# A change to a kernel

A Trainium2 kernel in Tile. Each change is traced through the code before it is run; then its result is given, and at the end why.

## The inputs

From the reference program:

~~~python
D_MODEL = 1024
BATCH = 1
SEQ = 512
DEPTH = 2
N_META = 16
D_MIX = 1024
FOURIER_HEADS = 4
FOURIER_HEAD_DIM = 64
D_FOURIER = FOURIER_HEADS * FOURIER_HEAD_DIM
POOL_WINDOWS = (2, 4, 8, 16)
N_POOL_GROUPS = 4
POOL_GROUP_DIM = 64
D_POOL = N_POOL_GROUPS * POOL_GROUP_DIM
MLA_HEADS = 4
QK_NOPE_DIM = 128
QK_ROPE_DIM = 64
V_HEAD_DIM = 128
D_ATTN = MLA_HEADS * V_HEAD_DIM
Q_LORA_RANK = 384
KV_LORA_RANK = 256
ROPE_THETA = 10000.0
QUERY_BLOCK = 128
NORM_EPS = 1e-6
IN_SIZES = (D_FOURIER, D_FOURIER, D_POOL, D_POOL, Q_LORA_RANK, KV_LORA_RANK, QK_ROPE_DIM, D_ATTN)
D_IN = 2 * D_FOURIER + 2 * D_POOL + Q_LORA_RANK + KV_LORA_RANK + QK_ROPE_DIM + D_ATTN
DEPTH_2 = 1
CHUNK = 64
N_MEM = 256
D_MIX_2 = D_MODEL
D_RNN = D_MIX_2 // 2
D_ATT = D_MIX_2 - D_RNN
N_RNN_BLOCKS = 8
RNN_BLOCK = D_RNN // N_RNN_BLOCKS
CONV_WIDTH = 4
RG_LRU_C = 8.0
N_ATT_HEADS = 8
ATT_HEAD_DIM = D_ATT // N_ATT_HEADS
LEFT_CHUNKS = 8
BAND = (LEFT_CHUNKS + 1) * CHUNK
REL_CLIP = 128
TOP_K = 2
def setup_inputs(seed=0):
    out = dict(first_inputs(seed))
    for name, value in second_inputs(seed + 1).items():
        if name != "x":
            out[name + "_2"] = value
    return out
def setup_inputs(seed=0):
    import zlib
    import numpy as np
    out = dict(_drawn_inputs(seed))
    spreads = {}
    factors = {'pool_scale': 3.003,
     'q_norm_w': 8.0,
     'kv_norm_w': 5.983,
     'rnn_ba_2': 4.992,
     'rnn_bx_2': 6.281,
     'gn_rnn_w_2': 2.768,
     'gn_att_w_2': 3.061,
     'ln2_w_2': 8.0,
     'mem_norm_w_2': 7.036,
     'router_group_b_2': 54.456,
     'router_expert_b_2': 39.752,
     'final_norm_w_2': 7.781,
     'ln3_w_2': 8.0}
    for name, (base, spread) in spreads.items():
        noise = np.random.default_rng([zlib.crc32(name.encode()), seed]).standard_normal(out[name].shape)
        drawn = base * np.exp(spread * noise) if base else spread * noise
        out[name] = jnp.asarray(drawn.astype(out[name].dtype))
    for name, factor in factors.items():
        out[name] = (out[name] * factor).astype(out[name].dtype)
    return out
~~~

## The kernel

This version passes the check below. Parts that the changes do not touch are left out, as marked.

~~~python
import math
from contextlib import ExitStack
from itertools import chain
import numpy as np
import concourse.bass as bass
import concourse.tile as tile
from concourse import mybir
F32 = mybir.dt.float32
F32R = mybir.dt.float32r
BF16 = mybir.dt.bfloat16
I32 = mybir.dt.int32
AF = mybir.ActivationFunctionType
OP = mybir.AluOpType
AX = mybir.AxisListType
PSUM = bass.MemoryType.PSUM
D = 1024
KT = D // 128
S = 512
NM = 16
L = S + NM
HL = L // 2
EPS = 1e-6
# ... lines 23 to 29 stand in the diff
    for name, k, depth in (("norm_w", 8, 2), ("q_norm_w", 3, 2), ("kv_norm_w", 2, 2), ("pool_scale", 2, 2),
                           ("final_norm_w", 8, 1), ("ln1_w_2", 8, 1), ("conv_w_2", 16, 1), ("conv_b_2", 4, 1),
                           ("rnn_ba_2", 4, 1), ("rnn_bx_2", 4, 1), ("rnn_lambda_2", 4, 1), ("gn_rnn_w_2", 4, 1),
                           ("gn_att_w_2", 4, 1), ("ln2_w_2", 8, 1), ("mem_norm_w_2", 8, 1), ("ln3_w_2", 8, 1),
                           ("final_norm_w_2", 8, 1)):
        for l in range(depth):
            _COLS[name, l] = (n, k)
            n += k
    return n
NCOL = _col_layout()
NSLAB = 59
NBIG = 3
WIN_ORDER = (0, 128, 256, 384, 1024, 1536, 512, 640, 768, 896, 1152, 1664, 1280, 1792, 1408, 1920)
NRING_A = 11
NRING_B = 3
PRE = range(7, 12)
ROOT = float(D) ** 0.5
# ... lines 47 to 50 left out
def _tables():
    parts = []
    n = 0
    def add(name, a):
        nonlocal n
        a = np.asarray(a, np.float32).reshape(128, -1)
        _TAB[name] = (n, a.shape[1])
        parts.append(a)
        n += a.shape[1]
    p = np.arange(128)
    add("ident", np.eye(128))
    add("tri", (p[:, None] < p[None, :]) - float(OFF) * np.eye(128))
# ... lines 63 to 80 left out
    for g, w in enumerate((2, 4, 8, 16)):
# ... lines 82 to 87 left out
def _dft():
    t = np.zeros((128, 5, L), np.float32)
    k = np.arange(264)
    for j, (t0, _) in enumerate(TK):
# ... lines 92 to 98 left out
NTAB = TABLES.shape[1]
DFT = _dft()
def body(ctx, tc, a, out, stop=None, dbg=None):
    nc = tc.nc
    mm = nc.tensor.matmul
    ACT = nc.scalar.activation
    V = nc.vector
    G = nc.gpsimd
    const = ctx.enter_context(tc.tile_pool(name="const", bufs=1))
    cr = ctx.enter_context(ExitStack())
    res = cr.enter_context(tc.tile_pool(name="res", bufs=1, side="right"))
    hT = res.tile([128, KT, L], F32, name="hT")
# ... lines 111 to 123 left out
    G.memset(mhalf, -0.5)
    ACT(mhalf[:, :1], mhalf[:, :1], AF.Copy)
    wps = cr.enter_context(ExitStack())
    wp = wraw = wps.enter_context(tc.tile_pool(name="wp", bufs=4, side="right"))
    def weights(K, segs):
        n = sum(x.shape[1] for _, x in segs)
        kc = 512 // n
        ws = []
        for k0 in range(0, K, kc):
# ... lines 133 to 135 left out
            for c0, x in segs:
                nc.sync.dma_start(rv[:, :, c0:c0 + x.shape[1]],
# ... lines 138 to 140 left out
            ACT(h, raw, AF.Copy)
            G.tensor_tensor(lo, raw, h.bitcast(F32), op=OP.subtract)
# ... lines 143 to 145 left out
    def mm3(ps, lh, ll, rh, rl, first, last):
        mm(ps, lh, rh, start=first, stop=False)
        mm(ps, lh, rl, start=False, stop=False)
        mm(ps, ll, rh, start=False, stop=last)
    cs = ctx.enter_context(ExitStack())
    sl = cs.enter_context(tc.tile_pool(name="sl", bufs=NSLAB))
    def slab(dt=F32, n=L):
        return sl.tile([128, L + 16], dt, name="slab")[:, :n]
    def split(x, h=None, lo=None, n=L):
        h = slab(F32R, n) if h is None else h
        lo = slab(F32R, n) if lo is None else lo
        ACT(h, x, AF.Copy)
        V.tensor_tensor(lo, x, h.bitcast(F32), op=OP.subtract)
        return h, lo
    def scaled_split(x, col, h=None, lo=None, n=L):
        h = slab(F32R, n) if h is None else h
        lo = slab(F32R, n) if lo is None else lo
        ACT(h, x, AF.Identity, scale=col)
        V.scalar_tensor_tensor(lo, x, col, h.bitcast(F32), op0=OP.mult, op1=OP.subtract)
        return h, lo
    def add_sq(acc, x, n=L, col=1.0, eng=None):
        sq = slab(n=n)
        ACT(sq, x, AF.Square, scale=col)
        if acc is not None:
            (eng or G).tensor_tensor(sq, acc, sq, op=OP.add)
        return sq
    with ExitStack() as c1:
        big = c1.enter_context(tc.tile_pool(name="big", bufs=NBIG))
        sm = c1.enter_context(tc.tile_pool(name="sm", bufs=4))
        tab1 = c1.enter_context(tc.tile_pool(name="tab1", bufs=1)).tile([128, NTAB - NT0], F32, name="tab1")
        pp = c1.enter_context(tc.tile_pool(name="pp", bufs=2, space=PSUM))
        pt_ = c1.enter_context(tc.tile_pool(name="pt", bufs=1, space=PSUM))
        p1_ = c1.enter_context(tc.tile_pool(name="p1", bufs=2, space=PSUM))
# ... lines 179 to 184 left out
        def rstd(acc, n, tiles):
# ... lines 186 to 188 left out
            for j, (t0, n_) in enumerate(tiles):
                n_ = n_ if w == 128 else w
                mm(p[:n_, j:j + 1], acc[:, t0:t0 + n_], ones[:, :1], start=True, stop=True)
            r = sm.tile([128, 8], F32, name="rs")
            if ragged:
                G.memset(r[:, nt - 1:nt], 1.0)
# ... lines 195 to 199 left out
            r2 = sm.tile([128, 8], F32, name="rstd")
            G.tensor_tensor(r2[:w, :nt], r[:w, :nt], mhalf[:w, :nt], op=OP.pow)
            return r2
        def bcast(r):
            p = ptt()
            for j in range(5):
                nc.tensor.transpose(p[:, j * 128:j * 128 + 106], r[:106, j:j + 1].to_broadcast([106, 128]),
# ... lines 207 to 214 left out
        def proj_g(w, X, evac, small=True, q0=0):
            K = len(X)
            n = (X[0][0].shape[1] - q0) // 2
            def run(p, hf):
                s = slice(q0 + hf * n, q0 + (hf + 1) * n)
                for k, (xh, xl) in enumerate(X):
                    mm3(p, w[k][0], w[k][1], xh[:, s], xl[:, s], k == 0, k == K - 1)
                    if k % 4 == 3 and k < K - 1:
                        yield
            if small:
                for hf in range(2):
                    p = p1t()[:, :n]
                    yield from run(p, hf)
                    evac(p, lambda t, hf=hf: t[:, hf * n:(hf + 1) * n])
                    yield
            else:
                p = ppt()
                for hf in range(2):
                    yield from run(p[:, hf, :n], hf)
                evac(p[:, :, :n], halves)
        def proj(w, X, evac, small=False, q0=0):
            for _ in proj_g(w, X, evac, small, q0):
                pass
        fillers = []
        def fill(n=1):
            while n > 0 and fillers:
# ... lines 241 to 243 left out
                except StopIteration:
                    fillers.pop(0)
        def rope(t, q0=0):
            u = slab(n=L - q0)
            for q in range(4):
                ACT(u[32 * q:32 * q + 32], t[32 * (q ^ 1):32 * (q ^ 1) + 32], AF.Copy)
# ... lines 250 to 253 left out
        def w_cols(l, c0):
            return weights(KT, [(0, a["w_in"][l][:, c0:c0 + 128])])
        def w_rows(l, m):
            return weights(KT, [(0, a["w_out"][l][:, 128 * m:128 * m + 128])])
        def layer(l, w0, X, acc, after):
# ... lines 259 to 269 left out
            def ahead(c0):
                i = todo.index(c0)
                for c in todo[i:i + 2]:
                    if c not in ready:
                        ready[c] = w_cols(l, c) if c is not None else weights(
                            KT, [(0, w_in[:, 1664:1728]), (64, w_in[:, 1664:1728])])
                return ready[c0]
            R = []
            def R1():
                if not R:
                    R.append(bcast(rstd(acc, D, TK)))
                return R[0]
            def inproj(c0, small=False, q0=0):
                t = slab(n=L - q0)
                proj(ahead(c0), X, lambda p, f: V.tensor_tensor(f(t), p, f(R1()[:, q0:]), op=OP.mult), small, q0)
                return t
            def gate_g(c0, t):
                g = slab(n=LQ)
                def evac(p, f):
                    V.tensor_tensor(f(g), p, f(R1()[:, q0:]), op=OP.mult)
                    ACT(f(t), f(g), AF.Tanh, scale=0.5)
                    V.scalar_tensor_tensor(f(t), f(t), 1.0, f(g), op0=OP.add, op1=OP.mult)
                yield from proj_g(ahead(c0), X, evac, q0=q0)
# ... lines 293 to 308 left out
            for k in range(2):
# ... lines 310 to 312 left out
                ACT(dhv[:106, 3 * k:3 * k + 3 - k], draw[:106, 1584 * k:2640 - 1056 * (1 - k)].rearrange(
                    "p (j k) -> p j k", k=L), AF.Copy)
# ... lines 315 to 339 left out
            for m in range(2):
                x = slab(n=L + 16)
                G.memset(x[:, :8], 0.0)
                G.memset(x[:, L + 8:], 0.0)
                proj(ahead(512 + 128 * m), X,
# ... lines 345 to 350 left out
            def a_gate(h):
                t = slab(n=LQ)
                sa[h] = t
                yield from gate_g(1728 + 128 * h, t)
                a_done[h] = True
            mix = [None] * 8
            def pool(m):
                zh, zl = split(pz[m])
                yield
                y = slab()
                for hf in range(2):
                    s = slice(q0 + hf * HQ, q0 + (hf + 1) * HQ)
                    p = p1t()[:, :HQ]
                    mm3(p, pwh[:, 128 * m:128 * m + 128], pwl[:, 128 * m:128 * m + 128], zh[:, s], zl[:, s], True, True)
                    ACT(y[:, s], p, AF.Identity, scale=C("pool_scale", l)[:, m:m + 1])
                    yield
                yf[2 + m] = y
            def fourier(m):
# ... lines 369 to 378 left out
                ACT(yb[:, :HL], p2[:, 1, :HL], AF.Copy)
# ... lines 380 to 385 left out
                yield
            def qk(h):
# ... lines 388 to 391 left out
                yield from proj_g(wq, Q, lambda p, f: split(p, f(qh), f(ql)))
                kf = slab()
                yield from proj_g(wk, KV, lambda p, f: V.tensor_tensor(f(kf), p, f(Rkv), op=OP.mult))
# ... lines 395 to 399 left out
            def scores(st8):
# ... lines 401 to 409 left out
                st = sm.tile([128, 4], F32, name="st")
# ... lines 411 to 413 left out
                ACT(halves(e)[:n], p[:n, :, :HL], AF.Exp, bias=st[:n, 1:2], scale=rqs[:n, i:i + 1],
                    accum_out=st[:n, 2:3])
# ... lines 416 to 577 left out
    with ExitStack() as c2:
        ca = c2.enter_context(ExitStack())
        pt_ = ca.enter_context(tc.tile_pool(name="pt2", bufs=2))
        sm = ca.enter_context(tc.tile_pool(name="sm2", bufs=4))
# ... lines 582 to 609 left out
        def proj_g(w, X, evac, n=S):
# ... lines 611 to 618 left out
        def run(g):
            for _ in g:
                pass
# ... lines 622 to 652 left out
        def tokens(w, X, nt, ps, c=512):
# ... lines 654 to 660 left out
        X = nrm.X
# ... lines 662 to 683 left out
        V.tensor_tensor(t4, ss2, r1, op=OP.mult)
        V.tensor_tensor(t4, t4, r1, op=OP.mult)
        r2 = rsqrt_cols(t4, D)
        r12 = sm.tile([128, 4], F32, name="r12", bufs=1)
        V.tensor_tensor(r12, r1, r2, op=OP.mult)
# ... lines 689 to 737 left out
        for m in range(4):
# ... lines 739 to 744 left out
            for j in range(1, 4):
                V.scalar_tensor_tensor(xc, xp[:, 1 + j:1 + j + S], cw[:, j:j + 1], xc, op0=OP.mult, op1=OP.add)
            xcs.append(xc)
        rn = {}
        m24 = md.tile([128, 4, S], F32, name="m24")
# ... lines 750 to 752 left out
        def rnn_gates(m):
# ... lines 754 to 757 left out
            xh, xl = split(xc, n=S)
            th = []
            for g in range(2):
                p = pm.tile([128, 512], F32, name="pm")
                c = slice(128 * m, 128 * m + 128)
                mm3(p, wax[g][0][:, c], wax[g][1][:, c], xh, xl, True, True)
                t = slab(n=S) if g else m24[:, m]
                ACT(t, p, AF.Tanh, scale=0.5, bias=hb[:, g, m:m + 1])
                th.append(t)
                yield
            at, it = th
            av = slab(n=S)
            ACT(av, at, AF.Exp, scale=nsp4[:, m:m + 1], bias=nsp4[:, m:m + 1])
            ACT(at, at, AF.Tanh, scale=psp4[:, m:m + 1], bias=psp4[:, m:m + 1])
            V.scalar_tensor_tensor(it, it, 1.0, xc, op0=OP.add, op1=OP.mult)
            a2 = slab(n=S)
            ACT(a2, av, AF.Square)
            V.scalar_tensor_tensor(at, a2, 1.0, at, op0=OP.add, op1=OP.mult)
            rn[m] = (av, at, it)
        def rnn_gelu(m):
            x = slab(n=S)
            yield from proj_g(win(512 + 128 * m), X, lambda p: V.tensor_tensor(x, p, R12, op=OP.mult))
            t = slab(n=S)
            ACT(t, x, AF.Square)
            V.tensor_scalar(t, t, 0.044715, 1.0, op0=OP.mult, op1=OP.add)
            V.tensor_tensor(t, t, x, op=OP.mult)
            ACT(t, t, AF.Tanh, scale=math.sqrt(2.0 / math.pi))
# ... lines 785 to 788 left out
        def rnn_scan():
            ACT(m24, m24, AF.Sqrt, scale=0.25)
            yield
            for m in range(4):
# ... lines 793 to 797 left out
                rn["acc"] = add_sq(rn.get("acc"), it, S)
                yield
        def rnn_norm():
            Rr = bcast(rsqrt_cols(tok_cols(rn["acc"]), 512))
            for m in range(4):
                V.scalar_tensor_tensor(yr[m], yr[m], C("gn_rnn_w_2")[:, m:m + 1], Rr, op0=OP.mult, op1=OP.mult)
                Y[m] = split(yr[m], n=S)
                yield
        PT = {}
        bias = {}
        def load_bias(h):
            b = slab(n=S)
            nc.sync.dma_start(b, a["bias"][h])
            G.memset(b[:64, S - 64:], -1e30)
            bias[h] = b
        def scores(h, i):
# ... lines 814 to 817 left out
            mm(p, q, kh[:, :n], start=True, stop=False)
            mm(p, q, kl[:, :n], start=False, stop=True)
            e = slab(n=n)
            st = sm.tile([128, 4], F32, name="st2")
            V.tensor_tensor_reduce(e, p, bias[h][:, S - n:], -1.0, 3e38, OP.add, OP.min, st[:, 0:1])
            ACT(e, e, AF.Exp, bias=st[:, 0:1], scale=-1.0, accum_out=st[:, 1:2])
            V.reciprocal(st[:, 2:3], st[:, 1:2])
            V.tensor_scalar(e, e, st[:, 2:3], None, op0=OP.mult)
# ... lines 826 to 836 left out
        def outputs(h):
# ... lines 838 to 844 left out
            if h % 2 == 0:
                yat[pr] = slab(n=S)
            r = slice(64 * (h % 2), 64 * (h % 2) + 64)
            ACT(yat[pr][r], p[r], AF.Copy)
        Xm, MK, MV = [], [], []
        wk = Ahead([(m, wcol(a["xk_w_2"][0], 128 * m)) for m in range(8)])
        wmv = Ahead([((g, k), wrow(a["xv_w_2"][0], k, 512 * g)) for g in range(2) for k in range(KT)])
        def mem_prep():
            for q, r in enumerate(mem_load()):
                for k in (2 * q, 2 * q + 1):
# ... lines 855 to 857 left out
                    yield
        def mem_k():
            for m in range(8):
                t = slab(n=256)
                yield from proj_g(wk(m), Xm, lambda p: V.tensor_tensor(t, p, Rm, op=OP.mult), n=256)
                u = slab(F32R, 512)
                MK.append(split(t, u[:, :256], u[:, 256:]))
        def mem_v():
            for g in range(2):
                ps = [pm.tile([128, 512], F32, name="pm") for _ in range(2)]
                yield from tokens(lambda k: wmv((g, k)), Xm, 2, ps)
# ... lines 869 to 873 left out
        rm = rsqrt_cols(tok_cols(macc, 2), D, 2)
        Rm = bcast(rm, 2)
        run(both(main, side, (2, 1)))
        fillers.extend([qk(2), both(qk(3), mem_prep(), (1, 1)), mem_k(), both(mem_v(), rnn_norm(), (2, 1))])
        for k in range(KT):
            ACT(x2(k), x2(k), AF.Identity, scale=C("final_norm_w")[:, k:k + 1])
            G.tensor_tensor(x2(k), x2(k), R1, op=OP.mult)
        prev = None
        for h in range(8):
# ... lines 883 to 886 left out
            for i in range(4):
                e = scores(h, i)
                fill(int(STEPS_2[h][i]))
                if prev is not None:
# ... lines 891 to 905 left out
        for m in range(4):
            V.scalar_tensor_tensor(ya[m], ya[m], C("gn_att_w_2")[:, m:m + 1], Ra, op0=OP.mult, op1=OP.mult)
            Y[4 + m] = split(ya[m], n=S)
        nrm = Norm(C("ln2_w_2"), S)
        for m in range(8):
            run(outs[m] if m < 2 else proj_g(wo(m), Y, lambda p: V.tensor_tensor(x2(m), x2(m), p, op=OP.add)))
# ... lines 912 to 917 left out
        op_ = cr.enter_context(tc.tile_pool(name="op", bufs=16, side="right"))
        wp = cr.enter_context(tc.tile_pool(name="wp4", bufs=4, side="right"))
        wraw = cr.enter_context(tc.tile_pool(name="wraw4", bufs=4, side="right"))
        sm = cs.enter_context(tc.tile_pool(name="sm4", bufs=4))
        X = nrm.X
# ... lines 923 to 925 left out
        def q_head(h):
            ts = []
            for m in (2 * h, 2 * h + 1):
                qh, ql = slab(F32R, S), slab(F32R, S)
                yield from proj_g(wq(m), X, lambda p: split(p, qh, ql))
                ts.append((qh, ql))
            Qx[h] = ts
        def xscores(h, i):
# ... lines 934 to 939 left out
            st = sm.tile([128, 4], F32, name="st2")
            V.tensor_reduce(st[:, 3:4], p, axis=AX.X, op=OP.max)
            V.tensor_scalar(st[:, 0:1], st[:, 3:4], r3s[:, i:i + 1], -1.0, op0=OP.mult, op1=OP.mult)
            e = slab(n=256)
            ACT(e, p, AF.Exp, bias=st[:, 0:1], scale=r3s[:, i:i + 1], accum_out=st[:, 1:2])
            V.reciprocal(st[:, 2:3], st[:, 1:2])
            V.tensor_scalar(e, e, st[:, 2:3], None, op0=OP.mult)
# ... lines 947 to 956 left out
        def xoutputs(h):
            for m in (2 * h, 2 * h + 1):
# ... lines 959 to 966 left out
                O[m] = split(p, op_.tile([128, S], F32R, name="o"), op_.tile([128, S], F32R, name="o"))
        run(q_head(0))
        r3 = rsqrt_cols(tok_cols(nrm.acc[0]), D)
        r3s = sm.tile([128, 4], F32, name="r3s", bufs=1)
        V.tensor_scalar(r3s, r3, 1.0 / 16, None, op0=OP.mult)
        prev = None
        for h in range(4):
            if h < 3:
                fillers.append(q_head(h + 1))
            for i in range(4):
                e = xscores(h, i)
                fill(2)
                if prev is not None:
# ... lines 980 to 987 left out
        ring_a = xpool.enter_context(tc.tile_pool(name="ring_a", bufs=1))
        xp_ = xpool.enter_context(tc.tile_pool(name="xp", bufs=1))
        xh = xp_.tile([128, 4, D], F32R, name="xh")
        xl = xp_.tile([128, 4, D], F32R, name="xl")
        sm = xpool.enter_context(tc.tile_pool(name="sm3", bufs=1))
        rp = c2.enter_context(tc.tile_pool(name="rp", bufs=2))
        ln3 = sm.tile([128, KT], F32, name="ln3")
        nc.sync.dma_start(ln3, a["ln3_w_2"][0].rearrange("(p k) -> p k", k=KT))
        rb = sm.tile([128, 40], F32, name="rb")
# ... lines 997 to 1001 left out
        for pr in range(1, NE // 2):
            steps += [("g", pr), ("d", pr - 1), ("u", pr)]
        steps.append(("d", NE // 2 - 1))
        ring = []
        for q, pr in steps:
            src, kk = parts[q]
            ring += [((q, e, hf), src[e].rearrange("(p k) f -> p k f", k=kk)[:, kk // 2 * hf:kk // 2 * (hf + 1)], kk // 2)
                     for hf in range(2) for e in (2 * pr, 2 * pr + 1)]
        PARTS = {6: [np.s_[:, :2], np.s_[:, 2:]], 4: [np.s_[:, :2], np.s_[:, 2:]],
                 2: [np.s_[:, :2], np.s_[:, 2:]]}
        for t in range(len(ring) - 4, len(ring)):
            q, e, hf = ring[t][0]
            ring[t] = ring[t][0], ed[e].rearrange("(p k) f -> p k f", k=4)[:, :, 512 * hf:512 * hf + 512], 4
        NRING = NRING_A + NRING_B
        rpools = [ring_a] * NRING_A
        cpre = ctx.enter_context(ExitStack())
        def load(n, first=False):
            todo = [t for t in range(len(ring)) if ring[t][0] not in RT and (t in PRE) == first]
            for t in todo[:n]:
                key, src, kk = ring[t]
                if t in PRE:
                    w = cpre.enter_context(tc.tile_pool(name=f"pre{t}", bufs=1)).tile([128, 2048], F32, name="pre")
# ... lines 1024 to 1027 left out
                if left not in PARTS:
                    nc.sync.dma_start(RT[key], src)
                elif t % 2:
                    for s in PARTS[left]:
                        for key, src, _ in ring[t - 1:t + 1]:
                            nc.sync.dma_start(RT[key][s], src[s])
# ... lines 1034 to 1039 left out
        wr = rp.tile([128, KT, 40], F32, name="wr", bufs=1)
        nc.sync.dma_start(wr, a["wr"].rearrange("p (k n) -> p k n", k=KT))
        V.tensor_tensor(wr, wr, C("ln3_w_2")[:, :, None].to_broadcast([128, KT, 40]), op=OP.mult)
        pl = po_.tile([128, 512], F32, name="po")
        zr = rp.tile([128, 164], F32, name="zr", bufs=1)
        V.memset(zr, 0.0)
        mm(pl[:, :164], zr[:, :128], zr, start=True, stop=False)
        sqs = rp.tile([128, S], F32, name="sqs", bufs=1)
        def router(m):
            sq = sqs if m == 0 else rp.tile([128, S], F32, name="sq4")
            ACT(sq, x2(m), AF.Square)
            if 0 < m < KT - 1:
                G.tensor_tensor(sqs, sqs, sq, op=OP.add)
            for j in range(4):
                mm(pl[:, 40 * j:40 * j + 40], x2(m)[:, 128 * j:128 * j + 128], wr[:, m], start=False, stop=False)
            return sq
        def tokens_first(m, late=False):
# ... lines 1057 to 1059 left out
            hv, lv = [t.rearrange("p j (k q) -> p j q k", k=8)[:, :, 16 * m:16 * m + 16] for t in (xh, xl)]
            xv = p.rearrange("p (j q k) -> p j q k", j=4, k=8)
            ACT(hv, xv, AF.Copy)
            if late:
                t = rp.tile([128, 512], F32, name="sq4")
                ACT(t, p, AF.Copy)
                xv = t.rearrange("p (j q k) -> p j q k", j=4, k=8)
            return (G if late else V).tensor_tensor(lv, xv, hv.bitcast(F32), op=OP.subtract)
        for m in range(8):
            run(proj_g(wx(m), O, lambda p: V.tensor_tensor(x2(m), x2(m), p, op=OP.add)))
# ... lines 1070 to 1072 left out
            if 1 < m < KT - 1:
# ... lines 1074 to 1076 left out
        for z, t in enumerate((sqs, sq7)):
            for j in range(4):
                last = mm(pl[:, 160 + j:161 + j], t[:, 128 * j:128 * j + 128], ones[:, :1], start=False,
                          stop=z == 1 and j == 3)
        r4 = sm.tile([128, 4], F32, name="r4")
        V.tensor_scalar(r4, pl[:, 160:164], 1.0 / D, EPS, op0=OP.mult, op1=OP.add)
        G.tensor_tensor(r4, r4, mhalf[:, :4], op=OP.pow)
        with tc.issue_after(last.ins):
            tokens_first(5, True)
            tokens_first(6, True)
        lg = sm.tile([128, 4, 40], F32, name="lg")
        for j in range(4):
            V.scalar_tensor_tensor(lg[:, j], pl[:, 40 * j:40 * j + 40], r4[:, j:j + 1], rb, op0=OP.mult, op1=OP.add)
        with tc.issue_after(last.ins):
# ... lines 1091 to 1094 left out
    cr.close()
    wx_ = ctx.enter_context(tc.tile_pool(name="wx", bufs=1))
    rpools += [ctx.enter_context(tc.tile_pool(name=f"ring_b{n}", bufs=1)) for n in range(NRING_B)]
    load(1)
    wk_ = ctx.enter_context(tc.tile_pool(name="wk", bufs=1))
    pg = ctx.enter_context(tc.tile_pool(name="pg", bufs=1, space=PSUM))
    pt_ = ctx.enter_context(tc.tile_pool(name="pt3", bufs=2, space=PSUM))
    def ptt(dt=F32):
        return pt_.tile([128, 512], dt, name="pt3")
    def W(q, e, k, c=0, n=512):
        if q != "d":
            return RT[q, e, k // 4][:, k % 4]
        if e >= NE - 2:
            return RT[q, e, c // 512][:, k, c % 512:c % 512 + n]
        return RT[q, e, k // 2][:, k % 2, c:c + n]
    def run(g):
# ... lines 1111 to 1151 stand in the diff
        def wide(t):
            return t[:, :, None].to_broadcast([128, 20, 8])
        lgv = lg.rearrange("p j (g e) -> p (j g) e", e=8)
        mx = [ti([20], f"mx{c}") for c in range(2)]
        eq = [ti([20, 8], f"eq{c}") for c in range(2)]
        oc = ti([20, 8], "oc")
        nth = ti([20, 8], "nth")
        oh2 = ro.tile([128, 2, 4, 32], F32, name="oh")
        oh = [oh2[:, c].rearrange("p j (g e) -> p j g e", g=4) for c in range(2)]
        def five(t):
            return t.rearrange("p (j g) e -> p j g e", g=5)
        within = ti([20, 8], "within")
        V.memset(within, 1.0)
        V.memset(within[:, :, :1], 0.0)
        def flat(t):
            return t.rearrange("p a b -> p (a b)")
        def maxima(x, c):
            V.tensor_reduce(mx[c], x, axis=AX.X, op=OP.max)
            V.tensor_tensor(eq[c], x, wide(mx[c]), op=OP.is_equal)
            V.tensor_tensor_scan(flat(nth), flat(within), flat(eq[c]), 0.0, op0=OP.mult, op1=OP.add)
        maxima(lgv, 0)
        V.scalar_tensor_tensor(oc, nth, 1.0, eq[0], op0=OP.is_equal, op1=OP.mult)
# ... lines 1174 to 1176 left out
        V.tensor_tensor(oh[0], five(oc)[:, :, 1:], goh[:, :, :, None].to_broadcast([128, 4, 4, 8]), op=OP.mult)
        maxima(x, 1)
        V.tensor_tensor(oh[1], five(eq[1])[:, :, 1:], goh[:, :, :, None].to_broadcast([128, 4, 4, 8]), op=OP.mult)
        V.scalar_tensor_tensor(oh[1], five(nth)[:, :, 1:], 1.0, oh[1], op0=OP.is_equal, op1=OP.mult)
        oh = [oh2[:, c] for c in range(2)]
        Mb = ti([4, 32], "Mb", BF16)
        V.tensor_tensor(Mb, oh[0], oh[1], op=OP.add)
        trib = ti([128], "trib", BF16)
        oneb = ti([128], "oneb", BF16)
        ACT(trib, T("tri"), AF.Copy)
        ACT(oneb, ones, AF.Copy)
        identb = sm.tile([128, 128], BF16, name="identb")
        V.tensor_copy(identb, ident)
        pp_ = pg.tile([128, 512], F32, name="pgb")
        for j in range(4):
            for i in range(j + 1):
                mm(pp_[:, 32 * j:32 * j + 32], trib if i == j else oneb, Mb[:, i], start=i == 0, stop=i == j)
        for i in range(4):
            mm(pp_[:, 128:160], oneb, Mb[:, i], start=i == 0, stop=i == 3)
        pv_ = pp_[:, :128].rearrange("p (j e) -> p j e", j=4)
        posx = sm.tile([128, 4, 32], F32, name="posx")
        with tc.issue_after(select(0, pv_).ins):
            V.tensor_copy(posx, pv_)
# ... lines 1200 to 1205 left out
            V.tensor_reduce(pm2[0], pr, axis=AX.X, op=OP.add)
# ... lines 1207 to 1212 left out
            for c, t in enumerate(pv5):
                V.tensor_tensor(pe[:, c], t[:, :, 1:], goh, op=OP.mult)
            V.tensor_reduce(p12, pe, axis=AX.X, op=OP.add)
# ... lines 1216 to 1219 left out
            cw = sm.tile([128, 2, 4], F32, name="cw")
            V.tensor_tensor(cw, p12, den[:, None, :].to_broadcast([128, 2, 4]), op=OP.mult)
            wt = ti([4, 32], "wt")
            t2 = ro.tile([128, 4, 32], F32, name="t2")
            V.tensor_tensor(wt, oh[0], cw[:, 0, :, None].to_broadcast([128, 4, 32]), op=OP.mult)
            V.tensor_tensor(t2, oh[1], cw[:, 1, :, None].to_broadcast([128, 4, 32]), op=OP.mult)
            V.tensor_tensor(wt, wt, t2, op=OP.add)
            aux = sm.tile([128, 4, 16, 9], BF16, name="aux")
            wv = wt.rearrange("p j (q e) -> p j q e", e=2)
            for q in range(3):
                aw = aux[:, :, :, q:6:3]
                last = V.tensor_copy(aw, wv)
                if q < 2:
                    V.tensor_tensor(wv, wv, aw, op=OP.subtract)
        with tc.issue_after(split7.ins):
            rr = ti([4], "rr")
            G.tensor_copy(rr, r4)
            for q in range(3):
                G.tensor_copy(aux[:, :, :, 6 + q], rr[:, :, None].to_broadcast([128, 4, 16]))
                if q < 2:
# ... lines 1240 to 1273 stand in the diff
    def scratch(pr, name):
# ... lines 1275 to 1281 stand in the diff
        if q == "d" and pr == 0:
# ... lines 1283 to 1294 stand in the diff
            for f in after.get(k, ()):
                f()
        return p
    def silu(pr, g):
        s_ = scratch(pr, "sg")
        ACT(s_, g, AF.Silu, scale=SC[pr][1][:, 1:2])
        return s_
    def combine(pr, u, s_):
        h = scratch(pr, "hh")
        V.scalar_tensor_tensor(h.rearrange("p (k f) -> p k f", k=4), u.rearrange("p (f k) -> p k f", k=4),
# ... lines 1305 to 1313 stand in the diff
        ACT(t, p, AF.Copy)
        yield
        pw = ptt()
        for i in range(4):
            mm(pw[:, :9], sb[i], aux[:, i, pr], start=i == 0, stop=i == 3)
        w = wk_.tile([128, 2], F32, name="wcol", bufs=4)
        for z in range(2):
            V.tensor_reduce(w[64 * z:64 * z + 64, 0:1], pw[64 * z:64 * z + 64, 3 * z:3 * z + 3], axis=AX.X, op=OP.add)
        V.tensor_reduce(w[:, 1:2], pw[:, 6:9], axis=AX.X, op=OP.add)
        SC[pr] = [t, w]
    def hidden(pr, h):
        p = ptt()
        for k in range(4):
            nc.tensor.transpose(p[:, 128 * k:128 * k + 128], h[:, 128 * k:128 * k + 128], ident)
        hT_ = scratch(pr, "sg").rearrange("p (k s) -> p k s", k=4)
        ACT(hT_, p.rearrange("p (k s) -> p k s", k=4), AF.Copy)
        return hT_
    def products(pr, hT_, ps, cols=((0, 512), (512, 512)), ks=range(4)):
        for k in ks:
            for c, n in cols:
                for z in range(2):
                    mm(ps[c // 512][64 * z:64 * z + 64, c % 512:c % 512 + n], hT_[:, k, 64 * z:64 * z + 64],
                       W("d", 2 * pr + z, k, c, n), start=k == 0, stop=k == 3)
            if k % 2 and len(cols) == 2:
                refill("d", pr, k // 2)
    def weigh(ps, w, c, n=512, rows=128):
        yh, yl = [SC["wk2"].tile([128, 512], F32R, name=f"{t}{c // 512}", bufs=2)[:rows, :n] for t in ("yh", "yl")]
        p = ps[c // 512][:rows, c % 512:c % 512 + n]
        ACT(yh, p, AF.Identity, scale=w[:rows, 0:1])
        V.scalar_tensor_tensor(yl, p, w[:rows, 0:1], yh.bitcast(F32), op0=OP.mult, op1=OP.subtract)
        return c, n, yh, yl
    def accumulators():
        return [pg.tile([128, 512], F32, name=n) for n in ("pgy", "pgz")]
    def down(pr, hT_):
        ps = accumulators()
        products(pr, hT_, ps)
        if pr == 0:
            cpre.close()
            rpools.append(ctx.enter_context(tc.tile_pool(name="ring_c", bufs=1)))
            load(5)
            wk2 = SC["wk2"] = ctx.enter_context(tc.tile_pool(name="wk2", bufs=1))
            SC["xtok"] = wk2.tile([128, 4, D], F32, name="xtok")
            for i in range(4):
                xv, hv, lv = [t[:, i].rearrange(f, k=8) for t, f in
                              ((SC["xtok"], "p (q k) -> p k q"), (xh.bitcast(F32), "p (k q) -> p k q"),
                               (xl.bitcast(F32), "p (k q) -> p k q"))]
                G.tensor_tensor(xv, hv, lv, op=OP.add)
        SC[pr] += [weigh(ps, SC[pr][1], c) for c in (0, 512)]
    def scatter(*prs):
        for i in range(4):
            for parts in zip(*[SC[pr][2:] for pr in prs]):
                c, n = parts[0][:2]
                p = pg.tile([128, 512], F32, name="pgs", bufs=2)[:, :n]
                ys = [(SC[pr][0], y) for pr, part in zip(prs, parts) for y in part[2:]]
                for q, (t, y) in enumerate(ys):
                    mm(p, t[:, 128 * i:128 * i + 128], y, start=q == 0, stop=q == len(ys) - 1)
                x = SC["xtok"][:, i, c:c + n]
                V.tensor_tensor(x, x, p, op=OP.add)
                yield
        for pr in prs:
            del SC[pr][2:]
    def free(n):
        q = [q for q in range(NRING + 1) if q not in [slot(len(ring) - 1 - z) for z in range(4)]][n]
        return rpools[q].tile([128, 2048], F32, name=f"ring{q}")
    def overflow(n_ov):
        with tc.For_i(0, n_ov, 1) as bi:
            e = nc.sync.value_load(ids[:1, bass.ds(bi, 1)], min_val=0, max_val=NE - 1)
            wv = {}
            for nm, src, kk in (("g", eg, 8), ("u", eu, 8), ("d", ed, 4)):
                for hf in range(2):
                    v = free(len(wv)).rearrange("p (k f) -> p k f", k=kk // 2)
                    nc.sync.dma_start(v, src[bass.ds(e, 1)].rearrange("o (p k) f -> p (o k) f", k=kk)[:, kk // 2 * hf:kk // 2 * (hf + 1)])
                    wv[nm, hf] = v
            ws = free(7)
            sc = [ws[:, 256 * c:256 * c + 256].rearrange("p (i s) -> p i s", i=4) for c in range(2)]
            for c in range(2):
                V.tensor_tensor(sc[c], i64[:, None, :].to_broadcast([128, 4, 64]),
                                ov[:, c, :, None].to_broadcast([128, 4, 64]), op=OP.is_equal)
# ... lines 1392 to 1401 stand in the diff
                    mm(p[:64], x[:, k, :64], wv[nm, k // 4][:, k % 4], start=k == 0, stop=k == KT - 1)
            w = wk_.tile([128, 2], F32, name="wcol", bufs=4)
            pw = ptt()
            for c in range(2):
                for i in range(4):
                    mm(pw[:64, :1], sc[c][:, i], cw[:, c, i:i + 1], start=c == 0 and i == 0, stop=c == 1 and i == 3)
            for i in range(4):
                mm(pw[:64, 1:2], s_[:, i, 0].bitcast(F32), r4[:, i:i + 1], start=i == 0, stop=i == 3)
            V.tensor_copy(w[:64], pw[:64, :2])
            sg = ws[:, 512:1024]
            ACT(sg[:64], ps[0][:64], AF.Silu, scale=w[:64, 1:2])
            h = ws[:, 1024:1536]
            V.scalar_tensor_tensor(h[:64].rearrange("p (k f) -> p k f", k=4),
                                   ps[1][:64].rearrange("p (f k) -> p k f", k=4), w[:64, 1:2],
                                   sg[:64].rearrange("p (f k) -> p k f", k=4), op0=OP.mult, op1=OP.mult)
# ... lines 1417 to 1419 left out
            hT_ = SC["wk2"].tile([128, 512], F32, name="hh").rearrange("p (k s) -> p k s", k=4)
            ACT(hT_[:, :, :64], p[:, :256].rearrange("p (k s) -> p k s", k=4), AF.Copy)
            pT = ptt()
            for i in range(4):
                nc.tensor.transpose(pT[:64, 128 * i:128 * i + 128], s_[:, i, 0].bitcast(F32), ident)
            t = wk_.tile([128, 512], F32R, name="selT", bufs=4)
            ACT(t[:64], pT[:64], AF.Copy)
            ps = [pg.tile([128, 512], F32, name=n) for n in ("pga", "pgb")]
            SC["o"] = [t[:64], w]
            for c in range(2):
                for k in range(4):
                    mm(ps[c][:64], hT_[:, k, :64], wv["d", k // 2][:, k % 2, 512 * c:512 * c + 512], start=k == 0, stop=k == 3)
                SC["o"].append(weigh(ps, w, 512 * c, 512, 64))
            run(scatter("o"))
    NP = NE // 2
    n_ov = None
    with tc.manual_schedule(engines={mybir.EngineType.PE}):
        g0 = gather(0)
        for _ in range(2):
            next(g0)
        pga = up_products(0, "g", {3: [lambda: run(g0)], 7: [lambda: run(select_t(0))]})
        s_ = silu(0, pga)
# ... lines 1442 to 1448 stand in the diff
                    next(st)
                    if pr > 2:
                        run(scatter(pr - 3, pr - 2))
                    run(st)
                    return hidden(pr - 1, h)
                got = []
                pga = up_products(pr, "g", {3: [lambda: got.append(middle())]})
                hT_ = got[0]
# ... lines 1457 to 1475 stand in the diff
                        col = C("final_norm_w_2")[:, 4 * c + k:4 * c + k + 1]
                        nc.tensor.transpose(p[:, 128 * k:128 * k + 128], col.to_broadcast([128, 128]), ident)
                    ACT(fnw[:, 512 * c:512 * c + 512], p, AF.Copy, scale=ROOT)
        run(scatter(NP - 2))
    xtok = SC["xtok"]
    pr = NP - 1
    ps = accumulators()
    hT_ = hidden(pr, h)
    products(pr, hT_, ps, ((0, 512),))
    SC[pr].append(weigh(ps, SC[pr][1], 0))
    run(scatter(pr))
    products(pr, hT_, ps, ((512, 512),), (0, 1))
    overflow(n_ov)
# ... lines 1489 to 1497 stand in the diff
        x = xtok[:, i, :512]
        G.tensor_tensor(x, x, fnw[:, :512], op=OP.mult)
    for i in range(2):
        before(i)
    SC[pr].append(weigh(ps, SC[pr][1], 512))
    for i in range(2, 4):
        before(i)
    for i, _ in enumerate(scatter(pr)):
        square(i, 512, 4 + i)
        G.tensor_tensor(st[:, i:i + 1], st[:, 4 + i:5 + i], st[:, i:i + 1], op=OP.add)
        r = st[:, 8 + i:9 + i]
        G.tensor_tensor(r, st[:, i:i + 1], mhalf[:, :1], op=OP.pow)
        x = xtok[:, i, :512]
        ACT(x, x, AF.Copy, scale=r)
        x = xtok[:, i, 512:]
        V.scalar_tensor_tensor(x, x, r, fnw[:, 512:], op0=OP.mult, op1=OP.mult)
        nc.sync.dma_start(out[0, 128 * i:128 * i + 128], xtok[:, i])
_OUTS = [((1, 512, 1024), 'float32')]
def layout(inputs):
# ... lines 1517 to 1530 left out
    for i, n in enumerate(("fourier_w", "pool_w")):
# ... lines 1532 to 1537 left out
    for i, n in enumerate(("rnn_wa_2", "rnn_wx_2")):
# ... lines 1539 to 1544 left out
    wr = np.concatenate([f["router_group_w_2"][0], np.zeros((D, 4), np.float32)]
                        + [f["router_expert_w_2"][0, g] for g in range(4)], 1)
    arr["wr"] = np.ascontiguousarray(wr.reshape(KT, 128, 40).transpose(1, 0, 2)).reshape(128, KT * 40)
# ... lines 1548 to 1553 left out
def kernel(**inputs):
# ... lines 1555 to 1558 left out
    for name, x in layout(inputs).items():
        arrays[f"in_{name}_dram"] = x
        args[name] = nc.dram_tensor(f"in_{name}_dram", x.shape, mybir.dt.from_np(x.dtype), kind="ExternalInput").ap()
    out = nc.dram_tensor("out_0_dram", _OUTS[0][0], F32, kind="ExternalOutput").ap()
    with tile.TileContext(nc) as tc:
        with ExitStack() as ctx:
            body(ctx, tc, args, out)
    r = _run(nc, [arrays], core_ids=[0])
    return r.results[0]["out_0_dram"]
~~~

## The check

Each version is built for the chip and then run in the instruction-level simulator with its race detector on. The run must end, and the outputs must be finite and agree with the reference within bounds. A version can fail by a data race, a semaphore race, a deadlock, NaN or inf, wrong values, a read of memory that it has not written, or a refusal by the build. The simulator fills memory that was never written with NaN and refuses most reads of bytes that still belong to an earlier tile. Tile gives a tile its slot at its first write; tiles of one tag take their slots in the order in which the code first writes them, while other ready work may be reordered; a deadlock over slots is found when the kernel is built.

## Change 1, to the kernel above

~~~diff
--- before.py
+++ after.py
@@ -23,7 +23,10 @@
 DEPTH = 2
 TK = [(0, 106), (106, 106), (212, 106), (318, 104), (422, 106)]
 NE = 32
-CAP = 64
+CAP = 48
+OB = 64
+NOB = 20
+GE = 8
 _COLS = {}
 def _col_layout():
     n = 0
@@ -1111,41 +1114,45 @@
         for _ in g:
             pass
     i64 = T("iota64")
-    XT, SEL, SELB = {}, {}, {}
+    SEL = {}
+    xt = wx_.tile([128, KT, CAP * GE + 16], F32, name="xT")
+    G.memset(xt[:, :, CAP * GE:], 0.0)
+    selb = wk_.tile([128, 4, 4, 64], BF16, name="selb")
+    G.memset(selb[:, :, :, CAP:], 0.0)
     def select(b, places=None):
-        s_ = wk_.tile([128, 4, 4, 64], F32R, name="sel")
+        s_ = wk_.tile([128, 4 * GE * CAP], F32R, name="sel").rearrange("p (i e s) -> p i e s", i=4, e=GE)
         for i in range(4):
-            last = V.tensor_tensor(s_[:, i], i64[:, None, :].to_broadcast([128, 4, 64]),
-                                   (posx if places is None else places)[:, i, 4 * b:4 * b + 4, None].to_broadcast([128, 4, 64]), op=OP.is_equal)
-        sb = wk_.tile([128, 4, 4, 64], BF16, name="selb", bufs=1)
-        if b:
-            V.tensor_copy(sb, s_.bitcast(F32))
-        else:
-            ACT(sb, s_.bitcast(F32), AF.Copy)
-        SEL[b], SELB[b] = s_, sb
+            last = V.tensor_tensor(s_[:, i], i64[:, None, :CAP].to_broadcast([128, GE, CAP]),
+                                   (posx if places is None else places)[:, i, GE * b:GE * b + GE, None].to_broadcast(
+                                       [128, GE, CAP]), op=OP.is_equal)
+        SEL[b] = s_
+        select_b(b, 0)
         return last
-    def gather(b, n=4):
-        if b not in XT:
-            XT[b] = wx_.tile([128, KT, 256], F32, name="xT")
-        for k in range(0, KT, 2):
-            p = pg.tile([128, 512], F32, name="pgs", bufs=2)
-            for q in range(2):
-                for i in range(4):
-                    for z, h3 in enumerate((xh, xl)):
-                        mm(p[:, 256 * q:256 * q + 256], h3[:, i, 128 * (k + q):128 * (k + q) + 128],
-                           SEL[b][:, i].rearrange("p e s -> p (e s)"), start=i == 0 and z == 0, stop=i == 3 and z == 1)
-            for q in range(2):
-                pq = p[:, 256 * q:256 * q + 256]
-                if k % 4 and b:
-                    V.tensor_scalar(XT[b][:, k + q], pq, ln3[:, k + q:k + q + 1], None, op0=OP.mult)
-                else:
-                    ACT(XT[b][:, k + q], pq, AF.Identity, scale=ln3[:, k + q:k + q + 1])
-            yield
-    ro = ctx.enter_context(tc.tile_pool(name="ro", bufs=1))
+    def select_b(b, hf):
+        x = SEL[b].bitcast(F32)
+        for i in range(4):
+            if b or hf:
+                V.tensor_copy(selb[:, i, :, :CAP], x[:, i, 4 * hf:4 * hf + 4])
+            else:
+                ACT(selb[:, i, :, :CAP], x[:, i, 4 * hf:4 * hf + 4], AF.Copy)
+    def gather(b):
+        sl_ = [SEL[b][:, i].rearrange("p e s -> p (e s)") for i in range(4)]
+        n = sl_[0].shape[1]
+        for k in range(KT):
+            p = pg.tile([128, 512], F32, name="pgs", bufs=2)[:, :n]
+            for i in range(4):
+                for z, h3 in enumerate((xh, xl)):
+                    mm(p, h3[:, i, 128 * k:128 * k + 128], sl_[i], start=i == 0 and z == 0, stop=i == 3 and z == 1)
+            if k % 2 and b:
+                V.tensor_scalar(xt[:, k, :n], p, ln3[:, k:k + 1], None, op0=OP.mult)
+            else:
+                ACT(xt[:, k, :n], p, AF.Identity, scale=ln3[:, k:k + 1])
+            if k % 2:
+                yield
     load(len(PRE) - 1, True)
     load(NRING_B - 1)
     with ExitStack() as c3:
-        rp = c3.enter_context(tc.tile_pool(name="rp3", bufs=1))
+        rp = ro = c3.enter_context(tc.tile_pool(name="rp3", bufs=1))
         def ti(shape, name, dt=F32):
             return rp.tile([128] + shape, dt, name=name)
         i32c = T("iota32")
@@ -1240,34 +1247,33 @@
                     G.tensor_tensor(rr, rr, aux[:, :, 0, 6 + q], op=OP.subtract)
         with tc.issue_after(last.ins):
             cnt = ro.tile([128, 32], F32, name="cnt")
-            V.tensor_scalar(cnt, pp_[:, 128:160], 1.0 / CAP, None, op0=OP.mult)
-            nv = S // CAP - 1
+            V.tensor_scalar(cnt, pp_[:, 128:160], float(-CAP), 1.0 / OB, op0=OP.add, op1=OP.mult)
+            nv = -(-(S - CAP) // OB)
             more = ro.tile([128, 4, 32], F32, name="t2").bitcast(BF16).rearrange("p j e -> p (j e)")[:, :32 * nv].rearrange(
                 "p (e q) -> p e q", q=nv)
             V.tensor_tensor(more, cnt[:, :, None].to_broadcast([128, 32, nv]),
-                            i32c[:, None, 1:1 + nv].to_broadcast([128, 32, nv]), op=OP.is_gt)
+                            i32c[:, None, :nv].to_broadcast([128, 32, nv]), op=OP.is_gt)
             nov = ro.tile([128, 32], F32, name="nov")
             V.tensor_reduce(nov, more, axis=AX.X, op=OP.add)
             inc = ro.tile([128, 32], F32, name="inc")
             V.tensor_tensor_scan(inc, ones[:, :32], nov, 0.0, op0=OP.mult, op1=OP.add)
             base = ro.tile([128, 32], F32, name="base")
             V.tensor_tensor(base, inc, nov, op=OP.subtract)
-            V.tensor_scalar(base, base, float(CAP), float(-CAP), op0=OP.mult, op1=OP.add)
+            V.tensor_scalar(base, base, float(OB), float(-CAP), op0=OP.mult, op1=OP.add)
             t2 = ro.tile([128, 4, 32], F32, name="t2")
             V.tensor_tensor(t2, posx, base[:, None, :].to_broadcast([128, 4, 32]), op=OP.add)
             V.scalar_tensor_tensor(t2, posx, float(CAP - OFF), t2, op0=OP.is_ge, op1=OP.mult)
             V.tensor_tensor(oh2, oh2, t2[:, None].to_broadcast([128, 2, 4, 32]), op=OP.mult)
             ov = sm.tile([128, 2, 4], F32, name="ov")
             V.tensor_reduce(ov, oh2, axis=AX.X, op=OP.add)
-            eb = ro.tile([128, 2, 4, 32], F32, name="oh").bitcast(BF16).rearrange("p c j (e z) -> p (c j z) e", z=4) if 0 else ro.tile(
-                [128, 2, 4, 32], F32, name="oh").bitcast(BF16).rearrange("p c j e -> p (c j) e").rearrange("p a (z e) -> p (a z) e", e=32)
-            V.tensor_tensor(eb, inc[:, None, :].to_broadcast([128, 16, 32]),
-                            i32c[:, :16, None].to_broadcast([128, 16, 32]), op=OP.is_le)
-            ebf = ro.tile([128, 17], F32, name="ebf")
-            V.tensor_copy(ebf[:, 16:], inc[:, 31:])
-            V.tensor_reduce(ebf[:, :16], eb, axis=AX.X, op=OP.add)
-            V.tensor_scalar(ebf[:, :16], ebf[:, :16], 31.0, None, op0=OP.min)
-            ids = sm.tile([128, 17], I32, name="ids")
+            eb = ro.tile([128, NOB, 32], BF16, name="eb")
+            V.tensor_tensor(eb, inc[:, None, :].to_broadcast([128, NOB, 32]),
+                            i32c[:, :NOB, None].to_broadcast([128, NOB, 32]), op=OP.is_le)
+            ebf = ro.tile([128, NOB + 1], F32, name="ebf")
+            V.tensor_copy(ebf[:, NOB:], inc[:, 31:])
+            V.tensor_reduce(ebf[:, :NOB], eb, axis=AX.X, op=OP.add)
+            V.tensor_scalar(ebf[:, :NOB], ebf[:, :NOB], 31.0, None, op0=OP.min)
+            ids = sm.tile([128, NOB + 1], I32, name="ids")
             V.tensor_copy(ids, ebf)
     SC = {}
     load(1, True)
@@ -1275,7 +1281,7 @@
         if pr:
             return SC["wk2"].tile([128, 512], F32, name=name)
         if "sel" not in SC:
-            SC["sel"] = wk_.tile([128, D], F32, name="sel")
+            SC["sel"] = wk_.tile([128, 4 * GE * CAP], F32, name="sel")[:, :D]
         return SC["sel"][:, :512] if name == "sg" else SC["sel"][:, 512:]
     place = {key: t for t, (key, _, _) in enumerate(ring)}
     def refill(q, pr, hf):
@@ -1283,12 +1289,12 @@
             return
         load(sum(place[q, e, hf] not in PRE for e in (2 * pr, 2 * pr + 1)))
     def up_products(pr, src, after=()):
-        b, q = pr // 2, 2 * (pr % 2)
+        q = 2 * pr % GE
         p = pg.tile([128, 512], F32, name="pga" if src == "g" else "pgb")
         after = dict(after)
         for k in range(KT):
             for z in range(2):
-                mm(p[64 * z:64 * z + 64], XT[b][:, k, 64 * (q + z):64 * (q + z) + 64], W(src, 2 * pr + z, k),
+                mm(p[64 * z:64 * z + 64], xt[:, k, CAP * (q + z):CAP * (q + z) + 64], W(src, 2 * pr + z, k),
                    start=k == 0, stop=k == KT - 1)
             if k % 4 == 3:
                 refill(src, pr, k // 4)
@@ -1305,9 +1311,9 @@
                                SC[pr][1][:, 1:2], s_.rearrange("p (f k) -> p k f", k=4), op0=OP.mult, op1=OP.mult)
         return h
     def select_t(pr):
-        b, q = pr // 2, 2 * (pr % 2)
+        q = 2 * pr % 4
         p = ptt(BF16)
-        sb = [SELB[b][:, i, q:q + 2].rearrange("p e s -> p (e s)") for i in range(4)]
+        sb = [selb[:, i, q:q + 2].rearrange("p e s -> p (e s)") for i in range(4)]
         for i in range(4):
             nc.tensor.transpose(p[:, 128 * i:128 * i + 128], sb[i], identb)
         t = wk_.tile([128, 512], F32R, name="selT", bufs=4)
@@ -1392,10 +1398,10 @@
             s_ = free(6)[:, :1024].bitcast(F32R).rearrange("p (i e s) -> p i e s", i=4, e=4)
             V.memset(s_.bitcast(F32), 0.0)
             V.tensor_tensor(s_[:, :, 0], sc[0], sc[1], op=OP.add)
-            V.tensor_scalar(ov, ov, float(-CAP), None, op0=OP.add)
+            V.tensor_scalar(ov, ov, float(-OB), None, op0=OP.add)
             SEL["o"] = s_
             run(gather("o"))
-            x = XT.pop("o")
+            x = xt
             ps = [pg.tile([128, 512], F32, name=n) for n in ("pga", "pgb")]
             for p, nm in zip(ps, "gu"):
                 for k in range(KT):
@@ -1442,7 +1448,6 @@
         h = combine(0, up_products(0, "u"), s_)
         hT_ = None
         for pr in range(1, NP):
-            b = pr // 2
             if pr % 2:
                 def middle():
                     st = select_t(pr)
@@ -1457,19 +1462,24 @@
             else:
                 st = select_t(pr)
                 next(st)
-                run(gather(b))
+                if 2 * pr % GE == 0:
+                    run(gather(2 * pr // GE))
                 run(st)
                 hT_ = hidden(pr - 1, h)
                 pga = up_products(pr, "g")
             down(pr - 1, hT_)
             s_ = silu(pr, pga)
-            if pr % 2 and b + 1 < NE // 4:
-                select(b + 1)
+            if pr % 2 and pr < NP - 1:
+                b, q = divmod(2 * pr + 2, GE)
+                if q:
+                    select_b(b, 1)
+                else:
+                    select(b)
             if pr == 4:
-                n_ov = nc.values_load(ids[:1, 16:17], min_val=0, max_val=16)
+                n_ov = nc.values_load(ids[:1, NOB:NOB + 1], min_val=0, max_val=NOB)
             h = combine(pr, up_products(pr, "u"), s_)
             if pr == NP - 2:
-                fnw = wk_.tile([128, D], F32, name="sel")
+                fnw = wk_.tile([128, 4 * GE * CAP], F32, name="sel")[:, :D]
                 for c in range(2):
                     p = ptt()
                     for k in range(4):
@@ -1489,9 +1499,9 @@
     products(pr, hT_, ps, ((512, 512),), (2, 3))
     st = sm.tile([128, 12], F32, name="stl")
     def square(i, c, m):
-        t = SC["wk2"].tile([128, 512], F32, name="hh") if i % 2 else wx_.tile([128, KT, 256], F32, name="xT")[:, :2].rearrange(
-            "p a b -> p (a b)")
-        ACT(t, xtok[:, i, c:c + 512], AF.Square, accum_out=st[:, m:m + 1])
+        t = SC["wk2"].tile([128, 512], F32, name="hh") if i % 2 else xt[:, :2, :256]
+        x = xtok[:, i, c:c + 512]
+        ACT(t, x if i % 2 else x.rearrange("p (a b) -> p a b", a=2), AF.Square, accum_out=st[:, m:m + 1])
     def before(i):
         square(i, 0, i)
         V.tensor_scalar(st[:, i:i + 1], st[:, i:i + 1], D * EPS, None, op0=OP.add)
~~~

### Trace

1. The hunks in order.
   - Constants: `CAP` goes from 64 to 48; `OB = 64`, `NOB = 20` and `GE = 8` are new.
   - `select`/`select_b`/`gather`: one `xt` `[128, 8, 400]` F32 and one `selb` `[128, 4, 4, 64]` BF16 replace the dictionaries. Tag `sel` grows to 1536 F32. `gather` uses PSUM tag `pgs` at 384 columns. `ro` becomes the same pool as `rp`.
   - Overflow counts: `nv`, `more`, `base`, a new tile `eb`, and `ebf` and `ids` of `NOB + 1` columns.
   - `scratch`: tag `sel`, 1536 wide, cut to `D`.
   - `up_products`: `q = 2 * pr % GE`, a 64-wide window at stride 48.
   - `select_t`: reads `selb` at `q = 2 * pr % 4`.
   - `overflow`: `ov` steps by `OB`; `x = xt`.
   - Main loop: gathers when `2 * pr % GE == 0`; `select_b(b, 1)` or `select(b)` after odd `pr`; the `fnw` shape changes.
   - `square`: scratch inside `xt`.

2. `xt` widths. At `pr = 0`, q is 0 and the windows are 0:64 and 48:112. At `pr = 3`, q is 6 and they are 288:352 and 336:400. `G.memset(xt[:, :, CAP * GE:], 0.0)` writes 384:400 and `gather` writes 0:384, so every column read is written. `next(g0)` twice fills k 0 to 3, and the hook at k = 3 fills k 4 to 7 before the matmul at k = 4. Closed.

3. Do rows 48 to 63 of an expert's block carry the next expert's tokens into the result? They hold finite products, but `G.memset(selb[:, :, :, CAP:], 0.0)` leaves zero selection columns there and `select_b` writes only `:CAP`. The rows of `selT` and the weights from `pw` are therefore 0, and the scatter adds 0. Closed.

4. Overflow arithmetic. `nv = -(-464 // 64)` is 8, and `more` needs 32*8 = 256 BF16, exactly the 128 F32 of tag `t2`. `(cnt - 48)/64 > q` for q from 0 counts ceil((cnt - 48)/64) blocks. With 1024 assignments and at least 49 for one block, at most 20 blocks arise, equal to `NOB`. `base` is 64 per earlier block minus 48, so the first overflowing rank lands at place 0 of its block, and `ov` steps by 64. `OFF` is defined in left-out lines; whether a non-overflow entry of 0 minus 64k could meet `iota64` at k of 16 or more cannot be decided here, and it would need 17 blocks.

5. `gather` operands. Moving width 384 stays under the 512 fp32 columns that the Trainium skill's PSUM page gives one bank. For `"o"`, n is 256 and only `:64` is read. `square` writes `xt[:, :2, :256]` from a matching `[128, 2, 256]` view. The operands are legal.

6. Space. `xt` grows by 4608 bytes and `sel` by 2048, while about 2.1 KB of `ro` leaves the long-lived set. `const` and other tiles are partly in left-out lines, so no exact total can be formed, and no finding rests on it.

7. Lifetime of `SEL[0]`, now read twice. `select(0, pv_)` writes a tile of tag `sel` and calls `select_b(0, 0)`, which copies experts 0 to 3 into `selb`. Experts 4 to 7 are copied later. At the end of trip `pr = 1`, `divmod(4, 8)` is (0, 4), so `select_b(0, 1)` runs `V.tensor_copy(selb[:, i, :, :CAP], x[:, i, 4:8])` with x = `SEL[0]`. The old code made its last reads of `SEL[0]` in `gather(0)` and the copy inside `select`.

8. Who takes tag `sel` in between? `s_ = silu(0, pga)` calls `scratch(0, "sg")`, which runs `SC["sel"] = wk_.tile([128, 4 * GE * CAP], F32, name="sel")`. Both tiles have the default tag `sel`. Pool `wk` is `bufs=1`, and neither call gives its own `bufs`. There is one slot. The first write of `SC["sel"]` is the Silu of `silu(0)`, and it needs the slot released by `SEL[0]`. A release depends on all accessors of the tile, and `select_b(0, 1)` is one of them. So `silu(0)` waits for `select_b(0, 1)`.

9. Can `select_b(0, 1)` be moved ahead of `silu(0)`? It is VectorE work, and other ready work may be reordered, so its position in the code alone is no obstacle. Its other dependency is on `selb`: it overwrites `[:, i, 0:4, :48]` of the single tile. `select_t(0)` reads `selb[:, i, 0:2]` and `select_t(1)` reads `selb[:, i, 2:4]`, both in transposes and in the `pw` matmuls. It must follow the PE work of `select_t(1)`.

10. When can the PE reach `select_t(1)`? PE is under `tc.manual_schedule(engines={mybir.EngineType.PE})`, so PE work keeps code order. For `pr = 1`, `middle` is the hook at k = 3 of `up_products(1, "g", ...)`, and its first action is `st = select_t(pr)`. The matmuls k = 0 to 3 of `up_products(1, "g")` therefore come first, and they write a new `pga` tile.

11. Slot of `pga`: `pg` is `bufs=1` and `pg.tile([128, 512], F32, name="pga" ...)` sets no other count. The `pga` of `pr = 0` is read by `ACT(s_, g, AF.Silu, ...)` in `silu(0)`. The first matmul of `up_products(1, "g")` must wait for that read.

12. The chain closes. `silu(0)` waits for the `sel` slot and so for `select_b(0, 1)`. That waits for the `select_t(1)` transposes, which follow the first `pga` matmul of `pr = 1`. That matmul waits for `silu(0)`. Is there a way out through a different first writer of `SC["sel"]`? `combine(0)` writes the other half, but it needs `s_` from `silu(0)` and tag `sel` still has one slot. Would dropping the PE order break the cycle? It might, but the printed `manual_schedule` covers the whole loop.

13. Later groups. For b of 1 to 3, `SC["sel"]` already exists and `scratch` uses `wk2` for `pr > 0`. `select(1)` runs at the end of `pr = 3` and `select_b(1, 1)` at the end of `pr = 5`, before `select(2)` takes the slot at `pr = 7`. `fnw` takes it at `pr = 14`, after `select_b(3, 1)` at `pr = 13`. Only the first group has an intervening user of the tag.

14. Weighing. The index, zero-padding and block-count changes hold. The fault met first, on every schedule that keeps PE order, is the slot cycle of step 12. It shows while the kernel is built, because scheduling finds no slot for the second `sel` tile. If the release were instead placed before the late read, the failure would be a read of bytes belonging to another tile, which is less likely given that a release depends on all accessors. The forecast is a deadlock over slots.

Verdict before the run: it deadlocks (chance of passing: 4 in 100).

### Result

The version deadlocked.

~~~text
DeadlockException: Deadlock detected!
Tile ring11_10906 (needed by I-10907, InstDMACopy from kernel.py::1032) is waiting for a slot of tag 'ring11' (without tag= or offset=, a tile's tag is its name) of pool 'ring_b0' (bufs=1); all of that tag's slots are held by ring11_10483.
Tile ring7_10867 (needed by I-10868, InstDMACopy from kernel.py::1032) is waiting for a slot of tag 'ring7' (without tag= or offset=, a tile's tag is its name) of pool 'ring_a' (bufs=1); all of that tag's slots are held by ring7_10398.
Tile ring8_10869 (needed by I-10870, InstDMACopy from kernel.py::1032) is waiting for a slot of tag 'ring8' (without tag= or offset=, a tile's tag is its name) of pool 'ring_a' (bufs=1); all of that tag's slots are held by ring8_10407.
Tile ring9_10871 (needed by I-10872, InstDMACopy from kernel.py::1032) is waiting for a slot of tag 'ring9' (without tag= or offset=, a tile's tag is its name) of pool 'ring_a' (bufs=1); all of that tag's slots are held by ring9_10409.
Tile ring10_10873 (needed by I-10874, InstDMACopy from kernel.py::1032) is waiting for a slot of tag 'ring10' (without tag= or offset=, a tile's tag is its name) of pool 'ring_a' (bufs=1); all of that tag's slots are held by ring10_10411.
Tile ring12_10908 (needed by I-10909, InstDMACopy from kernel.py::1032) is waiting for a slot of tag 'ring12' (without tag= or offset=, a tile's tag is its name) of pool 'ring_b1' (bufs=1); all of that tag's slots are held by ring12_10518.
Tile ring13_10918 (needed by I-10919, InstDMACopy from kernel.py::1032) is waiting for a slot of tag 'ring13' (without tag= or offset=, a tile's tag is its name) of pool 'ring_b2' (bufs=1); all of that tag's slots are held by ring13_10520.
Tile sel_10774 (needed by I-10775, InstActivation from kernel.py::1306) is waiting for a slot of tag 'sel' (without tag= or offset=, a tile's tag is its name) of pool 'wk' (bufs=1); all of that tag's slots are held by sel_10571.
[cut]
~~~

## Trying a fix

Steps 8 to 12 of the trace found it. sel_10774, needed by the Silu at 1306, is `SC["sel"]`; sel_10571 is `SEL[0]`, kept for `select_b(0, 1)`. The ring waits likely follow; the message is cut. Building half 1 from `posx` removes that late read without another slot.

~~~diff
--- before.py
+++ after.py
@@ -1132,5 +1132,8 @@
         x = SEL[b].bitcast(F32)
         for i in range(4):
-            if b or hf:
+            if hf:
+                V.tensor_tensor(selb[:, i, :, :CAP], i64[:, None, :CAP].to_broadcast([128, 4, CAP]),
+                                posx[:, i, GE * b + 4:GE * b + 8, None].to_broadcast([128, 4, CAP]), op=OP.is_equal)
+            elif b:
                 V.tensor_copy(selb[:, i, :, :CAP], x[:, i, 4 * hf:4 * hf + 4])
             else:
~~~

`SEL[0]` now has only the half 0 copies and `gather(0)` as readers, and both precede `silu(0)`, so the slot frees. `posx` holds the places that `select` compares for later groups, and no tile is added. `selb` still waits for `select_t(1)`, which no longer blocks `sel`. Remaining risks are a fault that the deadlock hid, and step 4's `OFF` question, which needs 17 overflow blocks. A pass is likely. Chance of passing: 83 in 100.

The patched version passed the check.

The patched version passed, so the cycle is gone and no second fault of the build or the values showed in the check; it was not run on a chip. The patch cures the fault. It gives up the second copy out of `SEL[b]`, which is now a fresh comparison with `posx` in all four groups, although only the first needed it. No other printed place needs the same mend. Step 4's `OFF` question stays open for inputs with 17 blocks.

## Why change 1 failed

A slot goes to the next tile of its tag only after the last accessor of the earlier one, and that accessor may not itself wait for the new tile's first writer. The reads of `selb` in `select_t(1)`, the PE's fixed code order and the one `pga` slot make it wait so here.

Before the change, `select` filled `selb` whole, and `gather(0)`, run in full before `silu(0)`, was the last reader of `SEL[0]`.

On a chip. The build stops while the instructions are being ordered, so no program exists and nothing reaches a chip.

The trace in hindsight. Steps 7 to 12 decided it and hold: the late read in `select_b(0, 1)`, the single `sel` slot, the PE order and the single `pga` slot. The message confirms the `sel` wait with an InstActivation as the waiting instruction; its printed part does not show the `selb` and `pga` links, which rest on the code. The patched version, which takes out only the late read, bears out that this read closed the cycle. Step 6 formed no total, and step 4 left the overflow entries open because `OFF` is in left-out lines. For the check the pass settles both: the patched version fits and its values agree for the tested inputs. Blocks of index 16 or more are not shown to have run. Step 14's alternative of a read of another tile's bytes did not occur.

To carry over. When a change adds a later read of a tile, find the later tile of its tag that needs its slot; in a one-slot tag that is the next tile first written. If that tile is first written before the read in the code, follow whether the read waits, through data, other slots or a fixed engine order, on that tile's first writer.
